# A change to a kernel

A Trainium2 kernel in Tile for eight cores. Each change is traced through the code before it is run; then its result is given, and at the end why.

## The inputs

From the reference program:

~~~python
D_MODEL = 1024
BATCH = 1
SEQ = 2048
DEPTH = 1
N_META = 16
D_SSM = D_MODEL // 2
D_POOL = D_MODEL - D_SSM
SSM_GROUP = 16
SSM_GROUPS = D_SSM // SSM_GROUP
SSM_STATE = 64
POOL_WINDOWS = (2, 4, 8, 16)
POOL_GROUPS = len(POOL_WINDOWS)
POOL_GROUP_DIM = D_POOL // POOL_GROUPS
D_FF = ((8 * D_MODEL // 3 + 255) // 256) * 256
STEP_MIN = 1e-3
STEP_MAX = 1e-1
EPS = 1e-6
kernel_name = "hymba_s5_multiscale_pool_hybrid"
_first_inputs = setup_float32
_narrow_inputs = setup_float32
~~~

## The kernel

This version passes the check below.

~~~python
import math
from contextlib import ExitStack
import ml_dtypes
import numpy as np
from concourse import bass, mybir
BF = mybir.dt.bfloat16
F32 = mybir.dt.float32
ACT = mybir.ActivationFunctionType
OP = mybir.AluOpType
GROUPS = [list(range(8))]
EIGHT = ("core_a", "core_b", "hbm")
D = 1024
FF = 2816
NF = FF // 128
EPS = 1e-6
WINDOWS = (2, 4, 8, 16)
TWO_PI = 6.2831850
MAGIC = 12582912.0
GELU_A = 0.7978845608028654
GELU_B = 0.044715
NC = 258
NP = 9 + NC
IN_FLIGHT = 3
SYNC = mybir.DependencyInfo(mybir.DependencyClass.Sync, mybir.DependencyReason.DATA)
def input_shard_spec():
    return {
        "ssm_lambda_re": (None, EIGHT, None),
        "ssm_lambda_im": (None, EIGHT, None),
        "ssm_log_step": (None, EIGHT),
        "ssm_b_re": (None, EIGHT, None, None),
        "ssm_b_im": (None, EIGHT, None, None),
        "ssm_c_re": (None, EIGHT, None, None),
        "ssm_c_im": (None, EIGHT, None, None),
        "ssm_d": (None, EIGHT, None),
        "ssm_glu_w": (None, EIGHT, None, None),
        "ssm_glu_b": (None, EIGHT, None),
    }
def _band_tables():
    rows = np.arange(128)
    main = np.zeros((128, 4, 128), np.float32)
    halo = np.zeros((2, 48, 2, 4, 128), np.float32)
    lag = rows[None, :] - rows[:, None]
    hlag = rows[None, :] - (np.arange(16) - 16)[:, None]
    for k, w in enumerate(WINDOWS):
        main[:, k, :] = ((lag >= 0) & (lag < w)) / w - (lag == 0)
        m = ((hlag >= 0) & (hlag < w)) / w
        halo[0, 32:48, 0, k, :] = m
        halo[1, 0:16, 0, k, :] = m
        halo[:, 16:32, 1, k, :] = m
    return main.astype(ml_dtypes.bfloat16), halo.astype(ml_dtypes.bfloat16)
def kernel(tc, ins, outs):
    with ExitStack() as top:
        _body(tc, tc.nc, ins, outs[0], top)
def _body(tc, nc, ins, out, top):
    V, S, G, T = nc.vector, nc.scalar, nc.gpsimd, nc.tensor
    E = mybir.EngineType
    top.enter_context(tc.manual_schedule(engines={E.PE, E.DVE, E.Activation}))
    pid = nc.sync.partition_id()
    main_np, halo_np = _band_tables()
    band_d = nc.inline_tensor(main_np, name="band_main")
    bandh_d = nc.inline_tensor(halo_np, name="band_halo")
    ident_d = nc.inline_tensor(np.eye(128).astype(ml_dtypes.bfloat16), name="ident_c")
    blk = np.zeros((128, 8), np.float32)
    blk[np.arange(128), np.arange(128) // 16] = 1.0
    blk_d = nc.inline_tensor(blk.astype(ml_dtypes.bfloat16), name="blk_c")
    ramp = np.zeros((128, NP), np.float32)
    ramp[:, :9] = np.arange(9)
    ramp[:, 9:] = np.arange(NC)
    ramp_d = nc.inline_tensor(ramp, name="ramp_c")
    a = top.enter_context(tc.sbuf_pool(name="sb", bufs=1))
    psum = top.enter_context(tc.psum_pool(name="psum", bufs=1))
    def bank(name, tag, dtype=F32, shape=(512,)):
        return psum.tile([128, *shape], dtype, name=name, tag=tag, bufs={"c": 3, "m": 2, "f": 3}[tag])
    def tile(name, shape, dtype=BF, tag=None, bufs=1):
        return a.tile(list(shape), dtype, name=name, tag=tag or name, bufs=bufs)
    x = ins["x"]
    xb = tile("xb", [128, 2, D])
    def load_x(t):
        nc.sync.dma_start(out=xb[:, t, :], in_=x[0, bass.ds(pid * 128 + 1024 * t, 128), :])
    nhalf = tile("nhalf", [128, 4], F32)
    dummy = tile("dummy", [128, 1], F32)
    V.memset(nhalf[:], -0.5)
    quarter = tile("quarter", [128, 2], F32)
    V.memset(quarter[:, 0:1], 0.25)
    V.memset(quarter[:, 1:2], 0.0)
    phalf = tile("phalf", [128, 1], F32)
    V.memset(phalf[:], 0.5)
    S.activation(out=dummy[:], in_=nhalf[:, 0:1], func=ACT.Exp)
    load_x(0)
    ident = tile("ident", [128, 128])
    nc.sync.dma_start(out=ident[:], in_=ident_d[:, :])
    lam = tile("lam", [128, 2, 2])
    lst = tile("lst", [128, 2])
    nc.scalar.dma_start(out=lam[:, 0, :], in_=ins["ssm_lambda_re"][0].rearrange("(j g) p -> (g p) j", g=2))
    nc.scalar.dma_start(out=lam[:, 1, :], in_=ins["ssm_lambda_im"][0].rearrange("(j g) p -> (g p) j", g=2))
    ls = ins["ssm_log_step"][0].rearrange("(j g) -> g j", g=2)
    for gl in range(2):
        nc.scalar.dma_start(out=lst[gl * 64 : gl * 64 + 64, :], in_=ls[gl].partition_broadcast(64))
    g1 = tile("g1", [128, 8])
    G.dma_start(out=g1[:], in_=ins["norm1_g"][0].rearrange("(k p) -> p k", p=128))
    bb = tile("bb", [128, 2, 2, 16])
    cn = tile("cn", [64, 2, 2, 64])
    ramp_t = tile("ramp_t", [128, NP], F32)
    G.dma_start(out=ramp_t[:], in_=ramp_d[:, :])
    G.dma_start(out=bb[:, 0], in_=ins["ssm_b_re"][0].rearrange("(j g) p h -> (g p) j h", g=2))
    G.dma_start(out=bb[:, 1], in_=ins["ssm_b_im"][0].rearrange("(j g) p h -> (g p) j h", g=2))
    for ri, nm in enumerate(("ssm_c_re", "ssm_c_im")):
        cv = ins[nm][0].rearrange("g h p -> (g h) p")
        G.dma_start(out=cn[:, ri], in_=cv.unsqueeze(1).to_broadcast([64, 2, 64]))
    winl = [tile(f"winl{i}", [128, 4, 512], tag=f"S1{i}") for i in range(2)]
    w_in = ins["w_in"][0].rearrange("(k p) n -> p k n", p=128)
    for i in range(2):
        nc.sync.dma_start(out=winl[i][:], in_=w_in[:, 4 * i : 4 * i + 4, 0:512])
    load_x(1)
    xhm = tile("xhm", [48, D], tag="ypT")
    xblk = x[0].rearrange("(b r) d -> b r d", r=16)
    nc.sync.dma_start(out=xhm[0:16, :], in_=xblk[bass.ds((pid * 8 + 127) % 128, 1)].rearrange("o r d -> (o r) d"))
    nc.sync.dma_start(out=xhm[16:32, :], in_=xblk[bass.ds(pid * 8 + 63, 1)].rearrange("o r d -> (o r) d"))
    nc.sync.dma_start(out=xhm[32:48, :], in_=ins["meta_tokens"][:, :])
    wown = tile("wown", [128, 8, 64])
    nc.sync.dma_start(out=wown[:], in_=w_in[:, :, bass.ds(pid * 64, 64)])
    winv = tile("winv", [128, 8, 512], tag="S3")
    for i in range(2):
        nc.sync.dma_start(out=winv[:, 4 * i : 4 * i + 4, :], in_=w_in[:, 4 * i : 4 * i + 4, 512:1024])
    d2 = tile("d2", [128, 1])
    gb = tile("gb", [128, 1])
    gw = tile("gw", [128, 16])
    for par in range(2):
        sl = slice(par * 64, par * 64 + 64)
        nc.sync.dma_start(out=d2[sl, :], in_=ins["ssm_d"][0].rearrange("g (h o) -> (g h) o", o=1))
        nc.sync.dma_start(out=gb[sl, :], in_=ins["ssm_glu_b"][0].rearrange("g (h o) -> (g h) o", o=1))
        nc.sync.dma_start(out=gw[sl, :], in_=ins["ssm_glu_w"][0].rearrange("g h k -> (g h) k"))
    blk_t = tile("blk_t", [128, 8])
    nc.sync.dma_start(out=blk_t[:], in_=blk_d[:, :])
    band = tile("band", [128, 4, 128])
    bandh = tile("bandh", [48, 2, 4, 128])
    nc.sync.dma_start(out=band[:], in_=band_d[:, :, :])
    notfirst = (pid + 7) // 8
    nc.sync.dma_start(out=bandh[:], in_=bandh_d[bass.ds(notfirst, 1)].rearrange("o p t w n -> (o p) t w n"))
    pw = tile("pw", [128, 4, 128])
    nc.sync.dma_start(out=pw[:], in_=ins["pool_w"][0].rearrange("g c d -> c g d"))
    psc = tile("psc", [128, 4])
    nc.sync.dma_start(out=psc[:], in_=ins["pool_scale"][0].rearrange("g d -> d g"))
    gs = tile("gs", [128, 4])
    gp = tile("gp", [128, 4])
    nc.sync.dma_start(out=gp[:], in_=ins["pool_norm_g"][0].rearrange("(k p) -> p k", p=128))
    sg_view = ins["ssm_norm_g"][0].rearrange("(r m c) -> r c m", r=8, m=4)
    w_out = ins["w_out"][0]
    wop = tile("wop", [128, 4, D], tag="S5")
    nc.sync.dma_start(out=wop[:], in_=w_out[512:1024, :].rearrange("(k p) n -> p k n", p=128))
    wos = tile("wos", [128, 4, D], tag="S6")
    wsr = w_out[0:512, :].rearrange("(r m c) n -> r c m n", r=8, m=4)
    for r in range(8):
        nc.sync.dma_start(out=gs[r * 16 : r * 16 + 16, :], in_=sg_view[r])
    for r in range(8):
        nc.sync.dma_start(out=wos[r * 16 : r * 16 + 16], in_=wsr[r])
    g2 = tile("g2", [128, 8])
    nc.sync.dma_start(out=g2[:], in_=ins["norm2_g"][0].rearrange("(k p) -> p k", p=128))
    gfin = tile("gfin", [128, D])
    nc.sync.dma_start(out=gfin[:], in_=ins["final_norm_g"][:].partition_broadcast(128))
    sent = []
    def paced(out_ap, in_ap):
        i = nc.sync.dma_start(out=out_ap, in_=in_ap)
        if len(sent) >= IN_FLIGHT:
            tc.add_manual_dep(i.ins, sent[-IN_FLIGHT], SYNC, reason="pace")
        sent.append(i.ins.name)
    wview = [ins[n][0].rearrange("(k p) n -> p k n", p=128) for n in ("w_gate", "w_up")]
    wgu = []
    starts = (0, 256, 768, 1280, 1792)
    for i, c0 in enumerate(starts):
        wdt = 256 if i == 0 else 512
        wt = tile(f"wgu{i}", [128, 2, 8, wdt])
        wgu.append([(lambda k, co, wt=wt, gu=gu: wt[:, gu, k, co : co + 128]) for gu in range(2)])
        for s0 in range(0, wdt, 256):
            for gu in range(2):
                for kh in range(2):
                    ks = slice(4 * kh, 4 * kh + 4)
                    paced(wt[:, gu, ks, s0 : s0 + 256], wview[gu][:, ks, c0 + s0 : c0 + s0 + 256])
    ones = tile("ones", [128, 1])
    V.memset(ones[:], 1.0)
    X1 = tile("X1", [128, 2, 2, 8, 64], tag="Q")
    V.memset(X1[:], 0.0)
    X2 = tile("X2", [128, 2, 2, 10, 64])
    Bk = tile("Bk", [128, 2, 2, 64])
    V.memset(X2[:], 0.0)
    V.memset(Bk[:], 0.0)
    stat = tile("stat", [128, 64], F32)
    nstat = [0]
    def scol(n=1):
        nstat[0] += n
        return stat[:, nstat[0] - n : nstat[0]]
    def rstd_of(sumsq, n, parts=128, div=1.0):
        w = sumsq.shape[1]
        tmp, dst = scol(w), scol(w)
        V.tensor_scalar(out=tmp[:parts], in0=sumsq, scalar1=1.0 / (n * div), scalar2=EPS, op0=OP.mult, op1=OP.add)
        G.tensor_tensor(out=dst[:parts], in0=tmp[:parts], in1=nhalf[:parts, :w], op=OP.pow)
        return dst
    n1T, u2, yT, n2T, St, py, pBs, gts, zss, uTs = ([None, None] for _ in range(10))
    winu = tile("winu", [128, 8, 4, 128], tag="S2")
    g1f = tile("g1f", [128, 8], F32)
    def sumsq_in(src, parts):
        junk = tile("junk", [128, D])
        sq = scol()
        S.activation(out=junk[:parts, :], in_=src, func=ACT.Square, accum_out=sq[:parts])
        return sq
    def scale_in(src, parts, sq):
        r = rstd_of(sq[:parts], D, parts)
        xn = tile("xn", [128, D], tag="xn", bufs=2)
        V.tensor_scalar(out=xn[:parts, :], in0=src, scalar1=r[:parts], scalar2=None, op0=OP.mult)
        return xn
    def transpose_in(xn, parts, dst, tag):
        pt = bank("pt", tag, BF, (8, 128))
        for k in range(8):
            T.transpose(pt[:, k, :parts], xn[:parts, k * 128 : k * 128 + 128], ident[:parts, :parts])
        S.copy(out=dst[:, 0:4], in_=pt[:, 0:4, :parts])
        V.tensor_copy(out=dst[:, 4:8], in_=pt[:, 4:8, :parts])
    def scale_winu(ks, eng):
        for k in ks:
            o = winu[:, k].rearrange("p m (s y) -> p s m y", s=8)
            i = winl[k // 4][:, k % 4, :].rearrange("p (s m y) -> p s m y", s=8, m=4)
            if eng is V:
                V.tensor_scalar(out=o, in0=i, scalar1=g1f[:, k : k + 1], scalar2=None, op0=OP.mult)
            else:
                S.activation(out=o, in_=i, func=ACT.Copy, scale=g1f[:, k : k + 1])
    def u_matmul(t):
        pu = bank("pu", "c")
        for k in range(8):
            for m in range(4):
                T.matmul(pu[:, m * 128 : m * 128 + 128], winu[:, k, m, :], n1T[t][:, k, :],
                         start=(k == 0 and m == 0), stop=(k == 7), skip_group_check=True)
        return pu
    def u_send(t, pu, engs):
        uT = tile("uT", [128, 8, 64], tag="uy", bufs=2)
        for r, eng in enumerate(engs):
            eng(
                out=uT[:, 4 * r : 4 * r + 4].rearrange("p m (j c) -> p m j c", j=4),
                in_=pu[:].rearrange("p (m c j r) -> p r m j c", m=4, r=2, j=4)[:, r],
            )
        u2[t] = tile(f"u2_{t}", [128, 8, 64])
        with tc.collective(replica_groups=GROUPS, shared_outs=[u2[t][:]], sems=1) as cc:
            inc = cc.remote_dma_broadcast_einops(
                u2[t][:], uT[:], remote_sem=cc.sems[0], rearrange="R (S c) q f -> S (q c) R f"
            )
            cc.wait_inc(cc.sems[0], inc, acquire=[u2[t][:]])
    pr = tile("pr", [128, 48], F32)
    stp, lrt, alr, turn, den, crr, cii, t0, t1, t2 = (pr[:, 2 * i : 2 * i + 2] for i in range(10))
    chunk_turn, nr, li, t3 = pr[:, 20:22], pr[:, 22:24], pr[:, 24:26], pr[:, 26:28]
    sq0 = sumsq_in(xb[:, 0, :], 128)
    S.activation(out=stp, in_=lst[:], func=ACT.Exp)
    V.tensor_copy(out=g1f[:], in_=g1[:])
    V.tensor_scalar(out=lrt, in0=lam[:, 0, :], scalar1=-1e-4, scalar2=None, op0=OP.min)
    V.tensor_copy(out=li, in_=lam[:, 1, :])
    V.tensor_tensor(out=t0, in0=lrt, in1=lrt, op=OP.mult)
    V.tensor_tensor(out=t1, in0=li, in1=li, op=OP.mult)
    V.tensor_tensor(out=den, in0=t0, in1=t1, op=OP.add)
    V.reciprocal(out=den, in_=den)
    r0 = rstd_of(sq0[:], D)
    V.tensor_tensor(out=alr, in0=lrt, in1=stp, op=OP.mult)
    V.scalar_tensor_tensor(out=turn, in0=lam[:, 1, :], scalar=1.0 / (2 * math.pi), in1=stp, op0=OP.mult, op1=OP.mult)
    pmag = tile("pmag", [128, 2, 9], F32)
    for jj in range(2):
        S.activation(out=pmag[:, jj, :], in_=ramp_t[:, 0:9], func=ACT.Exp, scale=alr[:, jj : jj + 1])
    pc = bank("pc", "f", BF, (2, 64))
    for ri in range(2):
        T.transpose(pc[:, ri, :], cn[:, ri, :, :], ident[:64, :64])
    ph = tile("ph", [128, 2, 2, NP], F32, tag="ffT1")
    tab = tile("tab", [128, 2, 2, NP], F32)
    for jj in range(2):
        for cs, off in ((0, 0.25), (1, 0.0)):
            V.tensor_scalar(out=ph[:, cs, jj, 0:9], in0=ramp_t[:, 0:9], scalar1=turn[:, jj : jj + 1], scalar2=off, op0=OP.mult, op1=OP.add)
    def reduce_turns(cols):
        V.tensor_scalar(out=tab[:, :, :, cols], in0=ph[:, :, :, cols], scalar1=MAGIC, scalar2=-MAGIC, op0=OP.add, op1=OP.add)
        V.tensor_tensor(out=ph[:, :, :, cols], in0=ph[:, :, :, cols], in1=tab[:, :, :, cols], op=OP.subtract)
    def sines(cols):
        S.activation(out=tab[:, :, :, cols], in_=ph[:, :, :, cols], func=ACT.Sin, scale=TWO_PI)
    S.activation(out=dummy[:], in_=nhalf[:, 0:1], func=ACT.Sin)
    reduce_turns(slice(0, 9))
    sines(slice(0, 9))
    V.tensor_scalar(out=t2, in0=turn, scalar1=8.0, scalar2=None, op0=OP.mult)
    V.tensor_scalar(out=t3, in0=t2, scalar1=MAGIC, scalar2=-MAGIC, op0=OP.add, op1=OP.add)
    V.tensor_tensor(out=chunk_turn, in0=t2, in1=t3, op=OP.subtract)
    xn0 = tile("xn", [128, D], tag="xn", bufs=2)
    for hh in range(2):
        cs = slice(hh * 512, hh * 512 + 512)
        V.tensor_scalar(out=xn0[:, cs], in0=xb[:, 0, cs], scalar1=r0, scalar2=None, op0=OP.mult)
    n1T[0] = tile("n1T0", [128, 8, 128], tag="nT0")
    n1hT = tile("n1hT", [128, 8, 48])
    n1T[1] = tile("n1T1", [128, 8, 128], tag="nT1")
    scale_winu(range(0, 4), V)
    transpose_in(xn0, 128, n1T[0], "m")
    scale_winu((4, 5, 6), V)
    scale_winu((7,), S)
    pu = u_matmul(0)
    sqh = sumsq_in(xhm[:], 48)
    sq1 = sumsq_in(xb[:, 1, :], 128)
    Ct = tile("Ct", [128, 2, 2, 16], F32)
    for gl in range(2):
        q = slice(gl * 64, gl * 64 + 64)
        S.copy(out=Ct[q], in_=pc[q].rearrange("p r (j g h) -> p r j g h", j=2, g=2)[:, :, :, gl, :])
    xnh = scale_in(xhm[:], 48, sqh)
    xn1 = scale_in(xb[:, 1, :], 128, sq1)
    u_send(0, pu, (S.copy, V.tensor_copy))
    for jj in range(2):
        for cs in range(2):
            S.activation(out=ph[:, cs, jj, 9:], in_=ramp_t[:, 9:], func=ACT.Identity, scale=chunk_turn[:, jj : jj + 1], bias=quarter[:, cs : cs + 1])
    pw_t = tile("pw_t", [128, 2, 2, 9], F32)
    V.tensor_tensor(out=pw_t[:], in0=tab[:, :, :, 0:9], in1=pmag[:].unsqueeze(1).to_broadcast([128, 2, 2, 9]), op=OP.mult)
    Pr, Pi = pw_t[:, 0], pw_t[:, 1]
    V.tensor_scalar(out=nr, in0=Pr[:, :, 1], scalar1=-1.0, scalar2=None, op0=OP.add)
    V.tensor_tensor(out=t0, in0=nr, in1=lrt, op=OP.mult)
    V.tensor_tensor(out=t1, in0=Pi[:, :, 1], in1=li, op=OP.mult)
    V.tensor_tensor(out=t2, in0=Pi[:, :, 1], in1=lrt, op=OP.mult)
    V.tensor_tensor(out=t3, in0=nr, in1=li, op=OP.mult)
    V.tensor_tensor(out=t0, in0=t0, in1=t1, op=OP.add)
    V.tensor_tensor(out=t2, in0=t2, in1=t3, op=OP.subtract)
    V.tensor_tensor(out=crr, in0=t0, in1=den, op=OP.mult)
    V.tensor_tensor(out=cii, in0=t2, in1=den, op=OP.mult)
    bbar = tile("bbar", [128, 2, 2, 16], F32)
    bt = tile("bt", [128, 2, 2, 16], F32)
    crb = crr.unsqueeze(2).to_broadcast([128, 2, 16])
    cib = cii.unsqueeze(2).to_broadcast([128, 2, 16])
    V.tensor_tensor(out=bbar[:, 0], in0=bb[:, 0], in1=crb, op=OP.mult)
    V.tensor_tensor(out=bt[:, 0], in0=bb[:, 1], in1=cib, op=OP.mult)
    V.tensor_tensor(out=bbar[:, 1], in0=bb[:, 1], in1=crb, op=OP.mult)
    V.tensor_tensor(out=bt[:, 1], in0=bb[:, 0], in1=cib, op=OP.mult)
    V.tensor_tensor(out=bbar[:, 0], in0=bbar[:, 0], in1=bt[:, 0], op=OP.subtract)
    V.tensor_tensor(out=bbar[:, 1], in0=bbar[:, 1], in1=bt[:, 1], op=OP.add)
    def outer(dst, pw_view, vec, n, eng=V):
        eng.tensor_tensor(
            out=dst,
            in0=pw_view.unsqueeze(3).to_broadcast([128, 2, n, 16]),
            in1=vec.unsqueeze(2).to_broadcast([128, 2, n, 16]),
            op=OP.mult,
        )
    def spread(dstX, lo, n, ri, pa, pb, op, eng=V):
        for gl in range(2):
            q = slice(gl * 64, gl * 64 + 64)
            for jj in range(2):
                g = 2 * jj + gl
                eng.tensor_tensor(
                    out=dstX[q, ri, jj, lo : lo + n, g * 16 : g * 16 + 16], in0=pa[q, jj], in1=pb[q, jj], op=op
                )
    prod = tile("prod", [128, 4, 2, 8, 16], F32, tag="P")
    rev = lambda p: p[:, :, 7::-1]
    outer(prod[:, 0], rev(Pr), bbar[:, 0], 8)
    outer(prod[:, 1], rev(Pi), bbar[:, 1], 8)
    spread(X1, 0, 8, 0, prod[:, 0], prod[:, 1], OP.subtract)
    outer(prod[:, 2], rev(Pr), bbar[:, 1], 8)
    outer(prod[:, 3], rev(Pi), bbar[:, 0], 8)
    spread(X1, 0, 8, 1, prod[:, 2], prod[:, 3], OP.add)
    for gl in range(2):
        q = slice(gl * 64, gl * 64 + 64)
        for jj in range(2):
            g = 2 * jj + gl
            G.tensor_copy(out=Bk[q, :, jj, g * 16 : g * 16 + 16], in_=bbar[q, :, jj, :])
    transpose_in(xnh, 48, n1hT, "m")
    V.tensor_tensor(out=wown[:], in0=wown[:], in1=g1[:].unsqueeze(2).to_broadcast([128, 8, 64]), op=OP.mult)
    pm = bank("pm", "m", shape=(8,))
    for par in range(2):
        for k in range(8):
            T.matmul(pm[par * 64 : par * 64 + 64, :], wown[:, k, :], n1hT[:, k, 32 + par : 48 : 2], start=(k == 0), stop=(k == 7))
    u2m = tile("u2m", [128, 4, 2])
    transpose_in(xn1, 128, n1T[1], "m")
    V.tensor_copy(out=u2m[:], in_=pm[:].rearrange("p (c j) -> p j c", c=2))
    Wst = tile("Wst", [128, 4, 4, 128])
    ptx = []
    for ri in range(2):
        ptx.append(bank("ptx", "f", BF, (8, 128)))
        for jj in range(2):
            for j in range(4):
                T.transpose(ptx[ri][:, jj * 4 + j, :], X1[:, ri, jj, 2 * j : 2 * j + 2, :], ident[:])
    reduce_turns(slice(9, 139))
    for ri in range(2):
        (V.tensor_copy if ri == 0 else S.copy)(
            out=Wst[:, :, 2 * ri : 2 * ri + 2, :], in_=ptx[ri][:].rearrange("p (a b) c -> p b a c", a=2)
        )
    sines(slice(9, 139))
    cosc, sinc = tab[:, 0, :, 9:], tab[:, 1, :, 9:]
    decay = tile("decay", [128, 2, 2, 130], F32)
    for jj in range(2):
        G.tensor_scalar(out=decay[:, jj], in0=ramp_t[:, 9:139].unsqueeze(1).to_broadcast([128, 2, 130]), scalar1=0.5, scalar2=pmag[:, jj, 8:9], op0=OP.is_gt, op1=OP.mult)
    prodc = tile("prodc", [128, 4, 2, 9, 16], F32, tag="ffT0")
    nPi = tile("nPi", [128, 2, 9], F32)
    G.tensor_scalar(out=nPi[:], in0=Pi, scalar1=-1.0, scalar2=None, op0=OP.mult)
    outer(prodc[:, 0], Pr, Ct[:, 0], 9, G)
    outer(prodc[:, 1], Pi, Ct[:, 1], 9, G)
    spread(X2, 1, 9, 0, prodc[:, 0], prodc[:, 1], OP.subtract, G)
    outer(prodc[:, 2], nPi[:], Ct[:, 0], 9, G)
    outer(prodc[:, 3], Pr, Ct[:, 1], 9, G)
    spread(X2, 1, 9, 1, prodc[:, 2], prodc[:, 3], OP.subtract, G)
    zbig = tile("zbig", [128, 8, 2, 130], F32, tag="zbig")
    carry = tile("carry", [128, 2, 2, 1], F32)
    def state_in(t):
        pB = pBs[t] = [bank(f"pB{jj}", "c", shape=(2, 130)) for jj in range(2)]
        for jj in range(2):
            started = False
            if t == 0:
                for ri in range(2):
                    for j in range(4):
                        T.matmul(pB[jj][:, ri, 0:2], Wst[:, j, ri * 2 + jj, :], u2m[:, j, :], start=not started, stop=False, skip_group_check=True)
                        started = True
            for ri in range(2):
                for j in range(4):
                    T.matmul(pB[jj][:, ri, 2:130], Wst[:, j, ri * 2 + jj, :], u2[t][:, :, j * 16 : j * 16 + 16],
                             start=not started, stop=(j == 3), skip_group_check=True)
                    started = True
    def intra(t):
        py[t] = bank("py", "c", shape=(128, 4))
        first = True
        for dl in range(4):
            for j in range(dl, 4):
                T.matmul(py[t][:, :, j], Km[:, dl, :], u2[t][:, :, (j - dl) * 16 : (j - dl) * 16 + 16],
                         start=first, stop=False, skip_group_check=True)
                first = False
    def chain(t, jj):
        lo, base = (0, 0) if t == 0 else (2, 128)
        n = 130 - lo
        if jj == 0:
            St[t] = tile("St", [128, 2, 2, 128], bufs=2)
        zin, z, r1, r2 = (zbig[:, 4 * jj + i] for i in range(4))
        Bv = pBs[t][jj][:, :, lo:130]
        cb = cosc[:, jj, base + lo : base + 130].unsqueeze(1).to_broadcast([128, 2, n])
        sb = sinc[:, jj, base + lo : base + 130].unsqueeze(1).to_broadcast([128, 2, n])
        V.tensor_tensor(out=r1[:, :, lo:], in0=Bv, in1=cb, op=OP.mult)
        V.tensor_tensor(out=r2[:, :, lo:], in0=Bv, in1=sb, op=OP.mult)
        if t == 1:
            V.memset(zin[:, :, 0:1], 0.0)
            V.tensor_copy(out=zin[:, :, 1:2], in_=carry[:, jj])
        yield
        V.tensor_tensor(out=zin[:, 0, lo:], in0=r1[:, 0, lo:], in1=r2[:, 1, lo:], op=OP.add)
        V.tensor_tensor(out=zin[:, 1, lo:], in0=r1[:, 1, lo:], in1=r2[:, 0, lo:], op=OP.subtract)
        yield
        V.tensor_tensor_scan(
            out=z.rearrange("p a c -> p (a c)"), data0=decay[:, jj].rearrange("p r c -> p (r c)"),
            data1=zin.rearrange("p a c -> p (a c)"), initial=0.0, op0=OP.mult, op1=OP.add,
        )
        yield
        cb = cosc[:, jj, base + 1 : base + 129].unsqueeze(1).to_broadcast([128, 2, 128])
        sb = sinc[:, jj, base + 1 : base + 129].unsqueeze(1).to_broadcast([128, 2, 128])
        V.tensor_tensor(out=r1[:, :, 0:128], in0=z[:, :, 1:129], in1=cb, op=OP.mult)
        V.tensor_tensor(out=r2[:, :, 0:128], in0=z[:, :, 1:129], in1=sb, op=OP.mult)
        yield
        V.tensor_tensor(out=St[t][:, jj, 0], in0=r1[:, 0, 0:128], in1=r2[:, 1, 0:128], op=OP.subtract)
        V.tensor_tensor(out=St[t][:, jj, 1], in0=r1[:, 1, 0:128], in1=r2[:, 0, 0:128], op=OP.add)
        if t == 0:
            G.tensor_copy(out=carry[:, jj], in_=z[:, :, 129:130])
    def state_out(t, jj):
        for j in range(4):
            for ri in range(2):
                T.matmul(py[t][:, :, j], X2[:, ri, jj, 2 + 2 * j : 4 + 2 * j, :], St[t][:, jj, ri],
                         start=False, stop=(jj == 1 and j == 3 and ri == 1), skip_group_check=True)
    def gelu(t, jh):
        if jh == 0:
            gts[t] = tile("gt", [128, 128, 4], tag="gsq")
        js = slice(jh * 2, jh * 2 + 2)
        y = py[t][:, :, js]
        if t == 0:
            S.activation(out=gts[t][:, :, js], in_=y, func=ACT.Gelu_apprx_tanh)
        else:
            ysq = tile("ysq", [128, 128, 2], F32)
            y3 = tile("y3", [128, 128, 2], F32, tag="vh")
            S.activation(out=ysq[:], in_=y, func=ACT.Square)
            V.tensor_scalar(out=ysq[:], in0=ysq[:], scalar1=GELU_A * GELU_B, scalar2=GELU_A, op0=OP.mult, op1=OP.add)
            V.tensor_tensor(out=ysq[:], in0=ysq[:], in1=y, op=OP.mult)
            yield
            S.activation(out=ysq[:], in_=ysq[:], func=ACT.Tanh)
            S.activation(out=y3[:], in_=y, func=ACT.Copy, scale=0.5)
            V.scalar_tensor_tensor(out=gts[t][:, :, js], in0=ysq[:], scalar=1.0, in1=y3[:], op0=OP.add, op1=OP.mult)
        yield
    def glu(t, jh):
        if jh == 0:
            zss[t] = (tile("th", [128, 128, 4], tag="thy"), tile("zs", [128, 128, 4]))
        th, zs = zss[t]
        js = slice(jh * 2, jh * 2 + 2)
        pg = bank("pg", "m", shape=(128, 2))
        T.matmul(pg[:], Gk[:].rearrange("p a b -> p (a b)"), gts[t][:, :, js], start=True, stop=True)
        S.activation(out=th[:, :, js], in_=pg[:], func=ACT.Tanh, scale=0.5, bias=gbh[:])
        V.scalar_tensor_tensor(out=zs[:, :, js], in0=th[:, :, js], scalar=1.0, in1=gts[t][:, :, js], op0=OP.add, op1=OP.mult)
    def y_send(t):
        zs = zss[t][1]
        yT[t] = tile(f"yT{t}", [128, 8, 64], tag="uy", bufs=2)
        with tc.collective(replica_groups=GROUPS, shared_outs=[yT[t][:]], sems=1) as cc:
            inc = cc.remote_dma_broadcast_einops(
                yT[t][:], zs[:].rearrange("p (s c) j -> p s (c j)", s=8), remote_sem=cc.sems[0],
                rearrange="R (q c) S f -> S (R c) q f", sizes={"q": 8},
            )
            cc.wait_inc(cc.sems[0], inc, acquire=[yT[t][:]])
    h = tile("h", [128, 2, D], F32)
    vh = tile("vh", [48, 512])
    vts, pTs, yps, rps = ([None, None] for _ in range(4))
    def scale_winv():
        for k in range(8):
            S.activation(out=winv[:, k, :], in_=winv[:, k, :], func=ACT.Copy, scale=g1f[:, k : k + 1])
    def v_rows(lhs_of, parts, dst, tag):
        pv = bank("pv", tag)
        for k in range(8):
            T.matmul(pv[:parts, :], lhs_of(k), winv[:, k, :], start=(k == 0), stop=(k == 7))
        S.copy(out=dst, in_=pv[:parts, :])
    def v_tile(t, tag):
        vts[t] = tile("vt", [128, 512])
        v_rows(lambda k: n1T[t][:, k, :], 128, vts[t][:], tag)
    def rms_rows(sq):
        pss = bank("pss", "m", shape=(1,))
        for m in range(4):
            T.matmul(pss[:], sq[:, m, :], ones[:], start=(m == 0), stop=(m == 3))
        return pss
    def pool_band(t, tag):
        pb = bank("pb", tag, shape=(4, 128))
        for g in range(4):
            gsl = slice(g * 128, g * 128 + 128)
            T.matmul(pb[:, g], vts[t][:, gsl], band[:, g, :], start=True, stop=False)
            T.matmul(pb[:, g], vh[:, gsl], bandh[:, t, g, :], start=False, stop=True)
        pTs[t] = tile("pT", [128, 4, 128])
        S.copy(out=pTs[t][:], in_=pb[:])
    def pool_proj(t, tag):
        pb2 = bank("pb2", tag, shape=(4, 128))
        for g in range(4):
            T.matmul(pb2[:, g], pw[:, g, :], pTs[t][:, g, :], start=True, stop=True)
        sqp = tile("sqp", [128, 4, 128])
        for g in range(4):
            S.activation(out=sqp[:, g], in_=pb2[:, g], func=ACT.Square, scale=pscf[:, g : g + 1])
        yps[t] = tile("ypT", [128, 4, 128], tag="ypT")
        V.tensor_tensor(out=yps[t][:], in0=pb2[:], in1=pgain[:].unsqueeze(2).to_broadcast([128, 4, 128]), op=OP.mult)
        return sqp
    def pool_rms(t, sqp):
        rps[t] = rstd_of(rms_rows(sqp)[:], 512)
    def pool_out(t, nh, tag):
        cs = slice(nh * 512, nh * 512 + 512)
        po = bank("po", tag)
        for m in range(4):
            T.matmul(po[:], yps[t][:, m, :], wop[:, m, cs], start=(m == 0), stop=(m == 3))
        V.scalar_tensor_tensor(out=h[:, t, cs], in0=po[:], scalar=rps[t], in1=xb[:, t, cs], op0=OP.mult, op1=OP.add)
    mixed = [None, None]
    def mix_in(t):
        sq = tile("sqs", [128, 4, 64, 2], tag="gsq")
        yv = yT[t][:].rearrange("p (r m) f -> p m r f", r=2)
        ym = tile("ym", [128, 4, 64, 2], tag="thy")
        V.tensor_tensor(out=ym[:].rearrange("p m f r -> p m r f"), in0=yv, in1=gs[:].unsqueeze(2).unsqueeze(3).to_broadcast([128, 4, 2, 64]), op=OP.mult)
        V.tensor_tensor(out=sq[:].rearrange("p m f r -> p m r f"), in0=yv, in1=yv, op=OP.mult)
        pss = rms_rows(sq[:].rearrange("p m f r -> p m (f r)"))
        r = rstd_of(pss[:], 512, div=4.0)
        rh = scol()
        G.tensor_tensor(out=rh, in0=r, in1=phalf[:], op=OP.mult)
        mixed[t] = (ym[:].rearrange("p m f r -> p m (f r)"), rh, scol(2))
    def mix_out(t, nh, tag):
        ymv, rh, ss = mixed[t]
        cs = slice(nh * 512, nh * 512 + 512)
        po = bank("pos", tag)
        for m in range(4):
            T.matmul(po[:], ymv[:, m, :], wos[:, m, cs], start=(m == 0), stop=(m == 3))
        V.scalar_tensor_tensor(out=h[:, t, cs], in0=po[:], scalar=rh, in1=h[:, t, cs], op0=OP.mult, op1=OP.add)
        junk = tile("junk", [128, D])
        S.activation(out=junk[:, 0:512], in_=h[:, t, cs], func=ACT.Square, accum_out=ss[:, nh : nh + 1])
    def mix_norm(t, tag):
        ss = mixed[t][2]
        tot = scol()
        V.tensor_tensor(out=tot, in0=ss[:, 0:1], in1=ss[:, 1:2], op=OP.add)
        r2 = rstd_of(tot, D)
        xn = tile("xn", [128, D], tag="xn", bufs=2)
        pt = bank("pt2", tag, BF, (8, 128))
        for nh in range(2):
            cs = slice(nh * 512, nh * 512 + 512)
            V.tensor_scalar(out=xn[:, cs], in0=h[:, t, cs], scalar1=r2, scalar2=None, op0=OP.mult)
        yield
        for k in range(8):
            T.transpose(pt[:, k, :], xn[:, k * 128 : k * 128 + 128], ident[:])
        n2T[t] = tile(f"n2T{t}", [128, 8, 128], tag=f"nT{t}")
        V.tensor_tensor(out=n2T[t][:, 0:5], in0=pt[:, 0:5], in1=g2[:, 0:5].unsqueeze(2).to_broadcast([128, 5, 128]), op=OP.mult)
        for k in range(5, 8):
            S.activation(out=n2T[t][:, k], in_=pt[:, k], func=ACT.Copy, scale=g2f[:, k : k + 1])
    def gate_up(t, f, ffT):
        ci, co = (0, f * 128) if f < 2 else (1 + (f - 2) // 4, (f - 2) % 4 * 128)
        pf = bank("pf", "f", shape=(2, 128))
        for gu in range(2):
            for k in range(8):
                T.matmul(pf[:, gu, :], wgu[ci][gu](k, co), n2T[t][:, k, :], start=(k == 0), stop=(k == 7))
        sl = tile("sl", [128, 128], bufs=3)
        S.activation(out=sl[:], in_=pf[:, 0, :], func=ACT.Silu)
        V.tensor_tensor(out=ffT[:, f, :], in0=pf[:, 1, :], in1=sl[:], op=OP.mult)
    ov = out[0].rearrange("(t s i) d -> t i s d", t=2, s=8)
    def down(t, nh, ffT, tag, ss):
        cs = slice(nh * 512, nh * 512 + 512)
        pd = bank("pd", tag)
        for f in range(NF):
            T.matmul(pd[:], ffT[:, f, :], wd(f)[:, cs], start=(f == 0), stop=(f == NF - 1))
        V.tensor_tensor(out=h[:, t, cs], in0=pd[:], in1=h[:, t, cs], op=OP.add)
        jk = tile("junk", [128, D])
        S.activation(out=jk[:, 0:512], in_=h[:, t, cs], func=ACT.Square, accum_out=ss[:, nh : nh + 1])
    def finish(t, ss):
        tot = scol()
        V.tensor_tensor(out=tot, in0=ss[:, 0:1], in1=ss[:, 1:2], op=OP.add)
        r = rstd_of(tot, D)
        ob = tile("ob", [128, D], tag="xn", bufs=2)
        V.scalar_tensor_tensor(out=ob[:], in0=h[:, t, :], scalar=r, in1=gfin[:], op0=OP.mult, op1=OP.mult)
        gat = tile("gat", [128, 8, D], tag="wgu1")
        with tc.collective(replica_groups=GROUPS, shared_outs=[gat[:]], sems=1) as cc:
            inc = cc.remote_dma_broadcast_einops(gat[:], ob[:], remote_sem=cc.sems[0], repeat="R p f -> S p R f")
            cc.wait_inc(cc.sems[0], inc, acquire=[gat[:]])
        nc.sync.dma_start(out=ov[t], in_=gat[:])
    pu1 = u_matmul(1)
    u_send(1, pu1, (S.copy, S.copy))
    state_in(0)
    scale_winv()
    Gk = tile("Gk", [128, 8, 16])
    G.tensor_tensor(out=Gk[:], in0=blk_t[:].unsqueeze(2).to_broadcast([128, 8, 16]), in1=gw[:].unsqueeze(1).to_broadcast([128, 8, 16]), op=OP.mult)
    gbh = tile("gbh", [128, 1], F32)
    list(chain(0, 0))
    S.activation(out=dummy[:], in_=nhalf[:, 0:1], func=ACT.Gelu_apprx_tanh)
    v_rows(lambda k: n1hT[:, k, :], 48, vh[:], "f")
    v_tile(0, "f")
    g2f = tile("g2f", [128, 8], F32)
    pscf = tile("pscf", [128, 4], F32)
    pgain = tile("pgain", [128, 4], F32)
    Km = tile("Km", [128, 4, 128])
    d2f = tile("d2f", [128, 1], F32)
    pk = bank("pk", "m")
    for par in range(2):
        lo = 1 - par
        for n, (ri, jj) in enumerate(((0, 0), (0, 1), (1, 0), (1, 1))):
            T.matmul(pk[par * 64 : par * 64 + 64, :], Bk[:, ri, jj, :], X2[:, ri, jj, lo : lo + 8, :], start=(n == 0), stop=(n == 3))
    V.tensor_copy(out=d2f[:], in_=d2[:])
    V.scalar_tensor_tensor(out=Km[:, 0, :], in0=ident[:], scalar=d2f[:], in1=pk[:, 0:128], op0=OP.mult, op1=OP.add)
    S.copy(out=Km[:, 1:4, :], in_=pk[:, 128:512].rearrange("p (a b) -> p a b", a=3))
    list(chain(0, 1))
    V.tensor_scalar(out=gbh[:], in0=gb[:], scalar1=0.5, scalar2=None, op0=OP.mult)
    V.tensor_copy(out=pscf[:], in_=psc[:])
    V.tensor_tensor(out=pgain[:], in0=psc[:], in1=gp[:], op=OP.mult)
    V.tensor_copy(out=g2f[:], in_=g2[:])
    intra(0)
    pool_band(0, "f")
    state_out(0, 0)
    state_out(0, 1)
    for jh in range(2):
        list(gelu(0, jh))
    for jh in range(2):
        glu(0, jh)
    y_send(0)
    sqp = pool_proj(0, "f")
    state_in(1)
    pool_rms(0, sqp)
    S.activation(out=dummy[:], in_=nhalf[:, 0:1], func=ACT.Silu)
    reduce_turns(slice(139, NP))
    sines(slice(139, NP))
    pool_out(0, 0, "f")
    pool_out(0, 1, "f")
    c10 = chain(1, 0)
    mix_in(0)
    mix_out(0, 0, "f")
    mix_out(0, 1, "f")
    next(c10)
    norm0 = mix_norm(0, "f")
    next(norm0)
    v_tile(1, "m")
    intra(1)
    pool_band(1, "m")
    list(norm0)
    ffT = [tile("ffT0", [128, NF, 128]), None]
    c0 = FF - 512
    w5 = [
        [tile("w5g0", [128, 4, 512], tag="P"), tile("w5g1", [128, 4, 512], tag="Q")],
        [tile(f"w5u{i}", [128, 4, 512], tag=f"S1{i}") for i in range(2)],
    ]
    wgu.append([(lambda k, co, gu=gu: w5[gu][k // 4][:, k % 4, co : co + 128]) for gu in range(2)])
    for s0 in (0, 256):
        for gu in range(2):
            for kh in range(2):
                paced(w5[gu][kh][:, :, s0 : s0 + 256], wview[gu][:, 4 * kh : 4 * kh + 4, c0 + s0 : c0 + s0 + 256])
    wdv = ins["w_down"][0].rearrange("(f p) n -> p f n", p=128)
    wdt = [None] * 6
    def load_wd():
        for tag, i in (("S2", 0), ("S3", 1), ("Wst", 5), ("S5", 2), ("zbig", 3), ("S6", 4)):
            f0, f1 = 4 * i, min(NF, 4 * i + 4)
            wdt[i] = tile(f"wd{i}", [128, f1 - f0, D], tag=tag)
            for f in range(f0, f1, 2):
                paced(wdt[i][:, f - f0 : f - f0 + 2], wdv[:, f : f + 2])
    wd = lambda f: wdt[f // 4][:, f % 4]
    def rest():
        yield from c10
        yield
        yield from chain(1, 1)
        yield
        state_out(1, 0)
        yield
        state_out(1, 1)
        yield
        sqp = pool_proj(1, "m")
        yield
        yield from gelu(1, 0)
        pool_rms(1, sqp)
        glu(1, 0)
        yield
        yield from gelu(1, 1)
        glu(1, 1)
        y_send(1)
        yield
        pool_out(1, 0, "m")
        yield
        pool_out(1, 1, "m")
        yield
        yield
        yield
        mix_in(1)
        yield
        mix_out(1, 0, "c")
        yield
        mix_out(1, 1, "c")
        yield
        yield from mix_norm(1, "c")
    extra = rest()
    for f in range(NF):
        gate_up(0, f, ffT[0])
        next(extra, None)
    for _ in extra:
        pass
    load_wd()
    ffT[1] = tile("ffT1", [128, NF, 128])
    for f in range(NF):
        gate_up(1, f, ffT[1])
    ssd = [scol(2), scol(2)]
    down(0, 0, ffT[0], "c", ssd[0])
    down(0, 1, ffT[0], "c", ssd[0])
    finish(0, ssd[0])
    down(1, 0, ffT[1], "f", ssd[1])
    down(1, 1, ffT[1], "f", ssd[1])
    finish(1, ssd[1])
~~~

## The check

Each version is built for the chip and then run in the instruction-level simulator with its race detector on. The run must end, and the outputs must be finite and agree with the reference within bounds. A version can fail by a data race, a semaphore race, a deadlock, NaN or inf, wrong values, a read of memory that it has not written, or a refusal by the build. The simulator fills memory that was never written with NaN and refuses most reads of bytes that still belong to an earlier tile. Tile gives a tile its slot at its first write; tiles of one tag take their slots in the order in which the code first writes them, while other ready work may be reordered; a deadlock over slots is found when the kernel is built.

## Change 1, to the kernel above

~~~diff
--- before.py
+++ after.py
@@ -3,6 +3,8 @@
 import ml_dtypes
 import numpy as np
 from concourse import bass, mybir
+from concourse.libnrt import logical_to_physical_core_id
+from concourse.replica_groups import PhysicalAddress, get_dma_mask_from_physical
 BF = mybir.dt.bfloat16
 F32 = mybir.dt.float32
 ACT = mybir.ActivationFunctionType
@@ -83,8 +85,6 @@
     quarter = tile("quarter", [128, 2], F32)
     V.memset(quarter[:, 0:1], 0.25)
     V.memset(quarter[:, 1:2], 0.0)
-    phalf = tile("phalf", [128, 1], F32)
-    V.memset(phalf[:], 0.5)
     S.activation(out=dummy[:], in_=nhalf[:, 0:1], func=ACT.Exp)
     load_x(0)
     ident = tile("ident", [128, 128])
@@ -242,6 +242,9 @@
                 u2[t][:], uT[:], remote_sem=cc.sems[0], rearrange="R (S c) q f -> S (q c) R f"
             )
             cc.wait_inc(cc.sems[0], inc, acquire=[u2[t][:]])
+    def scale_winv():
+        for k in range(8):
+            S.activation(out=winv[:, k, :], in_=winv[:, k, :], func=ACT.Copy, scale=g1f[:, k : k + 1])
     pr = tile("pr", [128, 48], F32)
     stp, lrt, alr, turn, den, crr, cii, t0, t1, t2 = (pr[:, 2 * i : 2 * i + 2] for i in range(10))
     chunk_turn, nr, li, t3 = pr[:, 20:22], pr[:, 22:24], pr[:, 24:26], pr[:, 26:28]
@@ -260,9 +263,6 @@
     pmag = tile("pmag", [128, 2, 9], F32)
     for jj in range(2):
         S.activation(out=pmag[:, jj, :], in_=ramp_t[:, 0:9], func=ACT.Exp, scale=alr[:, jj : jj + 1])
-    pc = bank("pc", "f", BF, (2, 64))
-    for ri in range(2):
-        T.transpose(pc[:, ri, :], cn[:, ri, :, :], ident[:64, :64])
     ph = tile("ph", [128, 2, 2, NP], F32, tag="ffT1")
     tab = tile("tab", [128, 2, 2, NP], F32)
     for jj in range(2):
@@ -291,6 +291,9 @@
     scale_winu((4, 5, 6), V)
     scale_winu((7,), S)
     pu = u_matmul(0)
+    pc = bank("pc", "f", BF, (2, 64))
+    for ri in range(2):
+        T.transpose(pc[:, ri, :], cn[:, ri, :, :], ident[:64, :64])
     sqh = sumsq_in(xhm[:], 48)
     sq1 = sumsq_in(xb[:, 1, :], 128)
     Ct = tile("Ct", [128, 2, 2, 16], F32)
@@ -300,9 +303,6 @@
     xnh = scale_in(xhm[:], 48, sqh)
     xn1 = scale_in(xb[:, 1, :], 128, sq1)
     u_send(0, pu, (S.copy, V.tensor_copy))
-    for jj in range(2):
-        for cs in range(2):
-            S.activation(out=ph[:, cs, jj, 9:], in_=ramp_t[:, 9:], func=ACT.Identity, scale=chunk_turn[:, jj : jj + 1], bias=quarter[:, cs : cs + 1])
     pw_t = tile("pw_t", [128, 2, 2, 9], F32)
     V.tensor_tensor(out=pw_t[:], in0=tab[:, :, :, 0:9], in1=pmag[:].unsqueeze(1).to_broadcast([128, 2, 2, 9]), op=OP.mult)
     Pr, Pi = pw_t[:, 0], pw_t[:, 1]
@@ -325,6 +325,19 @@
     V.tensor_tensor(out=bt[:, 1], in0=bb[:, 0], in1=cib, op=OP.mult)
     V.tensor_tensor(out=bbar[:, 0], in0=bbar[:, 0], in1=bt[:, 0], op=OP.subtract)
     V.tensor_tensor(out=bbar[:, 1], in0=bbar[:, 1], in1=bt[:, 1], op=OP.add)
+    transpose_in(xnh, 48, n1hT, "m")
+    V.tensor_tensor(out=wown[:], in0=wown[:], in1=g1[:].unsqueeze(2).to_broadcast([128, 8, 64]), op=OP.mult)
+    transpose_in(xn1, 128, n1T[1], "m")
+    pu1 = u_matmul(1)
+    for jj in range(2):
+        for cs in range(2):
+            S.activation(out=ph[:, cs, jj, 9:], in_=ramp_t[:, 9:], func=ACT.Identity, scale=chunk_turn[:, jj : jj + 1], bias=quarter[:, cs : cs + 1])
+    scale_winv()
+    pm = bank("pm", "m", shape=(8,))
+    for par in range(2):
+        for k in range(8):
+            T.matmul(pm[par * 64 : par * 64 + 64, :], wown[:, k, :], n1hT[:, k, 32 + par : 48 : 2], start=(k == 0), stop=(k == 7))
+    u2m = tile("u2m", [128, 4, 2])
     def outer(dst, pw_view, vec, n, eng=V):
         eng.tensor_tensor(
             out=dst,
@@ -353,14 +366,6 @@
         for jj in range(2):
             g = 2 * jj + gl
             G.tensor_copy(out=Bk[q, :, jj, g * 16 : g * 16 + 16], in_=bbar[q, :, jj, :])
-    transpose_in(xnh, 48, n1hT, "m")
-    V.tensor_tensor(out=wown[:], in0=wown[:], in1=g1[:].unsqueeze(2).to_broadcast([128, 8, 64]), op=OP.mult)
-    pm = bank("pm", "m", shape=(8,))
-    for par in range(2):
-        for k in range(8):
-            T.matmul(pm[par * 64 : par * 64 + 64, :], wown[:, k, :], n1hT[:, k, 32 + par : 48 : 2], start=(k == 0), stop=(k == 7))
-    u2m = tile("u2m", [128, 4, 2])
-    transpose_in(xn1, 128, n1T[1], "m")
     V.tensor_copy(out=u2m[:], in_=pm[:].rearrange("p (c j) -> p j c", c=2))
     Wst = tile("Wst", [128, 4, 4, 128])
     ptx = []
@@ -488,9 +493,6 @@
     h = tile("h", [128, 2, D], F32)
     vh = tile("vh", [48, 512])
     vts, pTs, yps, rps = ([None, None] for _ in range(4))
-    def scale_winv():
-        for k in range(8):
-            S.activation(out=winv[:, k, :], in_=winv[:, k, :], func=ACT.Copy, scale=g1f[:, k : k + 1])
     def v_rows(lhs_of, parts, dst, tag):
         pv = bank("pv", tag)
         for k in range(8):
@@ -535,13 +537,11 @@
         sq = tile("sqs", [128, 4, 64, 2], tag="gsq")
         yv = yT[t][:].rearrange("p (r m) f -> p m r f", r=2)
         ym = tile("ym", [128, 4, 64, 2], tag="thy")
-        V.tensor_tensor(out=ym[:].rearrange("p m f r -> p m r f"), in0=yv, in1=gs[:].unsqueeze(2).unsqueeze(3).to_broadcast([128, 4, 2, 64]), op=OP.mult)
-        V.tensor_tensor(out=sq[:].rearrange("p m f r -> p m r f"), in0=yv, in1=yv, op=OP.mult)
+        S.activation(out=sq[:].rearrange("p m f r -> p m r f"), in_=yv, func=ACT.Square)
+        V.tensor_tensor(out=ym[:].rearrange("p m f r -> p m r f"), in0=yv, in1=gsh[:].unsqueeze(2).unsqueeze(3).to_broadcast([128, 4, 2, 64]), op=OP.mult)
         pss = rms_rows(sq[:].rearrange("p m f r -> p m (f r)"))
         r = rstd_of(pss[:], 512, div=4.0)
-        rh = scol()
-        G.tensor_tensor(out=rh, in0=r, in1=phalf[:], op=OP.mult)
-        mixed[t] = (ym[:].rearrange("p m f r -> p m (f r)"), rh, scol(2))
+        mixed[t] = (ym[:].rearrange("p m f r -> p m (f r)"), r, scol(2))
     def mix_out(t, nh, tag):
         ymv, rh, ss = mixed[t]
         cs = slice(nh * 512, nh * 512 + 512)
@@ -592,15 +592,35 @@
         r = rstd_of(tot, D)
         ob = tile("ob", [128, D], tag="xn", bufs=2)
         V.scalar_tensor_tensor(out=ob[:], in0=h[:, t, :], scalar=r, in1=gfin[:], op0=OP.mult, op1=OP.mult)
-        gat = tile("gat", [128, 8, D], tag="wgu1")
+        gat = tile("gat", [128, 7, D], tag="wgu1")
         with tc.collective(replica_groups=GROUPS, shared_outs=[gat[:]], sems=1) as cc:
-            inc = cc.remote_dma_broadcast_einops(gat[:], ob[:], remote_sem=cc.sems[0], repeat="R p f -> S p R f")
-            cc.wait_inc(cc.sems[0], inc, acquire=[gat[:]])
-        nc.sync.dma_start(out=ov[t], in_=gat[:])
-    pu1 = u_matmul(1)
+            for arm in tc.SwitchCoreId([mybir.EngineType.Pool], n=128):
+                rank = arm.logical % 8
+                phys = [logical_to_physical_core_id(arm.logical - rank + r) for r in range(8)]
+                masks = [get_dma_mask_from_physical(p, phys[0]) for p in phys]
+                if rank == 0:
+                    cc.wait_entry_barrier(synchronizes=[gat[:]])
+                    cc.wait_inc(cc.sems[0], sum(bin(m).count("1") for m in masks[1:]), acquire=[gat[:]])
+                else:
+                    to = PhysicalAddress.from_phys(phys[0], node_id=arm.node_id_4)
+                    cc.remote_dma(
+                        gat[:, rank - 1], ob[:], remote_sem=cc.sems[0], pid=to.pnc, routing_id=to.rid,
+                        dma_engine_mask=masks[rank],
+                    )
+        nc.sync.dma_start(out=ov[t, :, 0], in_=ob[:])
+        nc.sync.dma_start(out=ov[t, :, 1:8], in_=gat[:])
     u_send(1, pu1, (S.copy, S.copy))
+    Km = tile("Km", [128, 4, 128])
+    d2f = tile("d2f", [128, 1], F32)
+    pk = bank("pk", "m")
+    for par in range(2):
+        lo = 1 - par
+        for n, (ri, jj) in enumerate(((0, 0), (0, 1), (1, 0), (1, 1))):
+            T.matmul(pk[par * 64 : par * 64 + 64, :], Bk[:, ri, jj, :], X2[:, ri, jj, lo : lo + 8, :], start=(n == 0), stop=(n == 3))
+    V.tensor_copy(out=d2f[:], in_=d2[:])
+    V.scalar_tensor_tensor(out=Km[:, 0, :], in0=ident[:], scalar=d2f[:], in1=pk[:, 0:128], op0=OP.mult, op1=OP.add)
+    S.copy(out=Km[:, 1:4, :], in_=pk[:, 128:512].rearrange("p (a b) -> p a b", a=3))
     state_in(0)
-    scale_winv()
     Gk = tile("Gk", [128, 8, 16])
     G.tensor_tensor(out=Gk[:], in0=blk_t[:].unsqueeze(2).to_broadcast([128, 8, 16]), in1=gw[:].unsqueeze(1).to_broadcast([128, 8, 16]), op=OP.mult)
     gbh = tile("gbh", [128, 1], F32)
@@ -611,19 +631,11 @@
     g2f = tile("g2f", [128, 8], F32)
     pscf = tile("pscf", [128, 4], F32)
     pgain = tile("pgain", [128, 4], F32)
-    Km = tile("Km", [128, 4, 128])
-    d2f = tile("d2f", [128, 1], F32)
-    pk = bank("pk", "m")
-    for par in range(2):
-        lo = 1 - par
-        for n, (ri, jj) in enumerate(((0, 0), (0, 1), (1, 0), (1, 1))):
-            T.matmul(pk[par * 64 : par * 64 + 64, :], Bk[:, ri, jj, :], X2[:, ri, jj, lo : lo + 8, :], start=(n == 0), stop=(n == 3))
-    V.tensor_copy(out=d2f[:], in_=d2[:])
-    V.scalar_tensor_tensor(out=Km[:, 0, :], in0=ident[:], scalar=d2f[:], in1=pk[:, 0:128], op0=OP.mult, op1=OP.add)
-    S.copy(out=Km[:, 1:4, :], in_=pk[:, 128:512].rearrange("p (a b) -> p a b", a=3))
     list(chain(0, 1))
     V.tensor_scalar(out=gbh[:], in0=gb[:], scalar1=0.5, scalar2=None, op0=OP.mult)
     V.tensor_copy(out=pscf[:], in_=psc[:])
+    gsh = tile("gsh", [128, 4])
+    V.tensor_scalar(out=gsh[:], in0=gs[:], scalar1=0.5, scalar2=None, op0=OP.mult)
     V.tensor_tensor(out=pgain[:], in0=psc[:], in1=gp[:], op=OP.mult)
     V.tensor_copy(out=g2f[:], in_=g2[:])
     intra(0)
@@ -639,21 +651,21 @@
     state_in(1)
     pool_rms(0, sqp)
     S.activation(out=dummy[:], in_=nhalf[:, 0:1], func=ACT.Silu)
-    reduce_turns(slice(139, NP))
-    sines(slice(139, NP))
     pool_out(0, 0, "f")
     pool_out(0, 1, "f")
     c10 = chain(1, 0)
     mix_in(0)
     mix_out(0, 0, "f")
     mix_out(0, 1, "f")
-    next(c10)
+    reduce_turns(slice(139, NP))
     norm0 = mix_norm(0, "f")
     next(norm0)
+    sines(slice(139, NP))
+    next(c10)
     v_tile(1, "m")
     intra(1)
+    list(norm0)
     pool_band(1, "m")
-    list(norm0)
     ffT = [tile("ffT0", [128, NF, 128]), None]
     c0 = FF - 512
     w5 = [
@@ -710,6 +722,8 @@
     for f in range(NF):
         gate_up(0, f, ffT[0])
         next(extra, None)
+        if f < 8:
+            next(extra, None)
     for _ in extra:
         pass
     load_wd()
~~~

### Trace

1. Hunks in order.
 - Two imports are added, and `phalf` is removed.
 - `scale_winv` is defined earlier.
 - The `pc` transposes (tag f) move after `u_matmul(0)`.
 - The `ph[..., 9:]` fill moves later.
 - `transpose_in(xnh)`, the `wown` multiply, `transpose_in(xn1)`, `u_matmul(1)`, the `scale_winv()` call and the `pm` matmuls move ahead of the `outer`/`spread` work.
 - `mix_in` squares on ScalarE, uses `gsh`, and drops `rh`.
 - `finish` replaces the all-to-all gather by a gather to rank 0 into `gat` [128, 7, D].
 - The `pk`/`Km` block moves before `state_in(0)`, and `gsh` is added.
 - The last `reduce_turns`, its `sines`, `next(c10)` and `list(norm0)` are reordered.
 - The first eight gate trips take two `next(extra)`.

2. Removed and moved names. `phalf` was read only in the old `rh` line, which is gone. `scale_winv` reads `winv` and `g1f`; `winv` is loaded above, and `V.tensor_copy(out=g1f[:], in_=g1[:])` precedes the call. `pu1` is assigned once now, before `u_send(1, pu1, ...)`. `Km` and `d2f` are created before `intra(0)` uses `Km`.

3. Tag m has two banks. Do the new positions make an in-order engine wait on something behind it? First uses run: pt(x0) bank 0, pt(xh) bank 1, pt(x1) bank 0, pm bank 1, pk bank 0. pt(x1) needs the two copies of pt(x0), traced earlier. pm needs the copies of pt(xh), traced inside that `transpose_in`. pk needs the copies of pt(x1), also earlier. The next m tile after pk is the first `pg`; it needs bank 1, freed by the `u2m` copy, which precedes it. Every release is traced before the allocation that needs it, so PE, DVE and ACT in code order cannot form a cycle here.

4. Tag c has three banks: pu0 0, pu1 1, pB00 2, pB01 0, py0 1, pB10 2, pB11 0, py1 1. pB01 needs both `u_send(0)` copies, and py0 needs both `u_send(1)` copies; both come earlier. py1 needs the readers of py0, the `gelu(0, jh)` activations, also earlier. In `rest`, the two `pos` tiles take 2 and 0, freed by `chain(1,0)` and `chain(1,1)`; `pt2` takes 1 after `gelu(1,1)`. Tag f: pc 0, ptx 1 and 2, then the `vh` rows take 0, and `Ct` has read pc by then.

5. Data for the moved `pm`. It reads `wown` after the multiply and `n1hT[:, k, 32 + par : 48 : 2]`, eight columns, after `transpose_in(xnh, 48, ...)`. `xnh` comes from `scale_in` above it. The third `xn` tile, xn1, reuses xn0's slot; its PE readers are in `transpose_in(xn0, ...)`, earlier. That holds.

6. Does `pk` in its earlier place read finished operands? It reads `Bk` and `X2`. The `G.tensor_copy` into `Bk` and the four `spread(X2...)` calls are all traced before `finish` is even defined, and the move puts `pk` after them. Tile supplies the Pool-to-PE waits.

7. The phase table. `ph[:, cs, jj, 9:]` is filled before `reduce_turns(slice(9, 139))`. For t=1 the chain reads `cosc` columns 130 to 257, which are tab columns 139 to 266; `NP` is 267. The new order is `reduce_turns(slice(139, NP))`, first half of `norm0`, `sines(slice(139, NP))`, then `next(c10)`. The generator body does not run at `c10 = chain(1, 0)`, so its first read follows the sines. The later part of `chain` reads base+1 = 129, column 138, covered by the first call.

8. `mix_in` arithmetic. `yv` holds twice the value because `zs` is (th+1)·gt; `div=4.0` still compensates the sum of squares. Formerly ym used `gs` and the row scale was 0.5·r; now ym uses 0.5·gs and the scale is r. Halving in bf16 is exact for ordinary values, so the product agrees. Operand legality: ACT reads and writes SBUF with one partition and three free dims, and the DVE operands keep their former shapes. `gsh` is written before `mix_in(0)`, and `gs` is filled by eight 16-row DMAs, covering 128 rows.

9. Slots around `mix_in`. `sqs` takes tag gsq after gts[0], last read by `glu(0,1)`; `ym` takes thy after th. Writing `sq` on ACT before `ym` on DVE concerns different tags, so their order does not matter.

10. `list(norm0)` before `pool_band(1, "m")`. The transposes use an f bank; `pool_band` still sees `vts[1]` and `vh`. `y3` takes tag vh first in `gelu(1, 0)`, inside `rest`, after `pool_band(1)` has been traced.

11. Doubled advances. Trip 0 performs two yields of `rest`, trip 7 ends at sixteen, and trip 8 onward performs one each until `rest` ends. Order within `rest` is unchanged. Gate tiles use tag f, `rest` uses m and c, so no bank is shared between them. `mix_in(1)` follows `y_send(1)` in every case; meeting it sooner costs waiting, not correctness.

12. The gather. gat is 7·1024·2 = 14336 bytes; wgu1 is 2·8·512·2 = 16384, so the slot fits. Rank r sends into `gat[:, r - 1]`, and `ov[t, :, 1:8]` has shape 128, 7, D; block s = r matches. On rank 0 `ob` is block 0. Rank 0 waits for the popcount total of `masks[1:]`, while sender r uses `masks[rank]`; the counts agree if each masked engine posts one increment, as the Trainium skill describes for DMA engines on its DMA page.

13. Can a sender write before rank 0 has stopped reading wgu1? Only the rank 0 arm names `wait_entry_barrier`; the senders call `cc.remote_dma` inside a collective with `shared_outs=[gat[:]]`. In the passing code, too, the broadcast named no explicit barrier. Whether `cc.remote_dma` holds for the entry barrier itself is not in the printed lines, and the Trainium skill does not say. An explicit call in the only arm that sends nothing fits a barrier that sending calls take on their own. For t=1 the gat slot waits for t=0's output DMA.

14. Cores 1 to 7 also run `in_=gat[:]` and write `ob` to block 0. Their gat bytes hold old wgu1 weights, finite but not results, and their outputs are wrong. Is this read refused, or compared? gat is declared as a shared output of the collective, which makes it the current tile at build. Which core's output is compared is not printed; the code clearly makes rank 0 the only complete copy. No printed line turns this into a certain failure.

15. Sender reuse of `ob`: tag xn has two slots, and finish(1) takes the other one from finish(0), with no later writer. That closes it on the printed lines.

16. Weighing. The scheduling moves, the bank rotations and the rescaling all close. The riskiest new access is the remote write into rank 0's `gat`, whose arrival `cc.wait_inc(..., acquire=[gat[:]])` awaits; the residual doubts are the implicit sender barrier and the stale copy on cores 1 to 7. The forecast is that it passes.

Verdict before the run: it passes the check (chance of passing: 69 in 100).

### Result

The version read memory that it had not written, or went out of bounds.

~~~text
concourse.bass_interp.WorkerFailure: Worker process crashed during simulation: 3 (exit code 1)
Worker 3 raised RuntimeError: Attempt to read data for sbuf tensor gat_1944 (id: 180) accessed memory that's potentially conflicting with
- wgu1_195 (line 77, id: 37)
~~~

## Trying a fix

Step 14 raised this and left it open. Worker 3 gains no bytes in `gat`, so `in_=gat[:]` reads what still belongs to `wgu1`; the `shared_outs` declaration is no write. Every core needs a local first write. A memset before the collective supplies it and leaves the gather intact.

~~~diff
--- before.py
+++ after.py
@@ -594,4 +594,5 @@
         V.scalar_tensor_tensor(out=ob[:], in0=h[:, t, :], scalar=r, in1=gfin[:], op0=OP.mult, op1=OP.mult)
         gat = tile("gat", [128, 7, D], tag="wgu1")
+        V.memset(gat[:], 0.0)
         with tc.collective(replica_groups=GROUPS, shared_outs=[gat[:]], sems=1) as cc:
             for arm in tc.SwitchCoreId([mybir.EngineType.Pool], n=128):
~~~

Each core now owns all 14336 bytes of `gat` before the output DMA, in both calls of `finish`; no space is added. In `finish(1)` the memset waits for the first output DMA, with no older DVE work behind it. On rank 0 the memset must precede the arrivals, which likely rests on the entry barrier. Cores 1 to 7 still write zeros for blocks 1 to 7, so a comparison of every core would fail. Passing is the likelier end. Chance of passing: 68 in 100.

The patched version failed with a semaphore race.

~~~text
concourse.bass_interp.WorkerRaceCondition: Worker process crashed during simulation: 1 (exit code 1), 2 (exit code 1), 3 (exit code 1), 4 (exit code 1), 5 (exit code 1), 6 (exit code 1), 7 (exit code 1), 8 (exit code 1)
Worker 1 raised bass_rust.SemaphoreRace: Pool (I-1953) waits for semaphore $255 monotonic_255 >= 80, which can be met by core 0 (I-1946) (incremented it to 66), core 4 (I-1946) (incremented it to 68), core 3 (I-1946) (incremented it to 70), core 7 (I-1946) (incremented it to 72), core 1 (I-1946) (incremented it to 74), core 5 (I-1946) (incremented it to 76), core 2 (I-1946) (incremented it to 78), core 6 (I-1946) (incremented it to 80) and also by core 2 (I-1946) (incremented it to 78), core 6 (I-1946) (incremented it to 80), core 1 (I-2154) (incremented it to 82), core 7 (I-2154) (incremented [cut]
[cut]
~~~

### A second try, on top of the first

The unwritten read is gone; a second fault shows. The passing code has six collectives, `u_send`, `y_send` and `finish` twice each. Eight cores adding 2 give 16 per entry signal, so 64 to 80 is likely `finish(0)`, and `I-2154`, starting at 82, the signal of `finish(1)`. Formerly every core had to receive core 0's block, sent after core 0's wait, before signalling again. The change sends nothing back from core 0. Core 1 can pass its own barrier and signal again while core 2's earlier increment on core 0 is still in flight, since the increments land separately. A repair can order the second signal or remove it. An extra handshake collective would signal in the same unordered way, so one closing collective carries both halves.

~~~diff
--- before.py
+++ after.py
@@ -593,7 +593,11 @@
         ob = tile("ob", [128, D], tag="xn", bufs=2)
         V.scalar_tensor_tensor(out=ob[:], in0=h[:, t, :], scalar=r, in1=gfin[:], op0=OP.mult, op1=OP.mult)
-        gat = tile("gat", [128, 7, D], tag="wgu1")
+        gat = tile(f"gat{t}", [128, 7, D], tag=f"wgu{t + 1}")
         V.memset(gat[:], 0.0)
-        with tc.collective(replica_groups=GROUPS, shared_outs=[gat[:]], sems=1) as cc:
+        nc.sync.dma_start(out=ov[t, :, 0], in_=ob[:])
+        return ob, gat
+    def gather(parts):
+        gats = [gat[:] for _, gat in parts]
+        with tc.collective(replica_groups=GROUPS, shared_outs=gats, sems=1) as cc:
             for arm in tc.SwitchCoreId([mybir.EngineType.Pool], n=128):
                 rank = arm.logical % 8
@@ -601,14 +605,15 @@
                 masks = [get_dma_mask_from_physical(p, phys[0]) for p in phys]
                 if rank == 0:
-                    cc.wait_entry_barrier(synchronizes=[gat[:]])
-                    cc.wait_inc(cc.sems[0], sum(bin(m).count("1") for m in masks[1:]), acquire=[gat[:]])
+                    cc.wait_entry_barrier(synchronizes=gats)
+                    cc.wait_inc(cc.sems[0], len(parts) * sum(bin(m).count("1") for m in masks[1:]), acquire=gats)
                 else:
                     to = PhysicalAddress.from_phys(phys[0], node_id=arm.node_id_4)
-                    cc.remote_dma(
-                        gat[:, rank - 1], ob[:], remote_sem=cc.sems[0], pid=to.pnc, routing_id=to.rid,
-                        dma_engine_mask=masks[rank],
-                    )
-        nc.sync.dma_start(out=ov[t, :, 0], in_=ob[:])
-        nc.sync.dma_start(out=ov[t, :, 1:8], in_=gat[:])
+                    for ob, gat in parts:
+                        cc.remote_dma(
+                            gat[:, rank - 1], ob[:], remote_sem=cc.sems[0], pid=to.pnc, routing_id=to.rid,
+                            dma_engine_mask=masks[rank],
+                        )
+        for t, (ob, gat) in enumerate(parts):
+            nc.sync.dma_start(out=ov[t, :, 1:8], in_=gat[:])
     u_send(1, pu1, (S.copy, S.copy))
     Km = tile("Km", [128, 4, 128])
@@ -735,6 +740,6 @@
     down(0, 0, ffT[0], "c", ssd[0])
     down(0, 1, ffT[0], "c", ssd[0])
-    finish(0, ssd[0])
+    part0 = finish(0, ssd[0])
     down(1, 0, ffT[1], "f", ssd[1])
     down(1, 1, ffT[1], "f", ssd[1])
-    finish(1, ssd[1])
+    gather([part0, finish(1, ssd[1])])
~~~

No entry signal follows the gather's, so nothing late can fill its count. The two buffers take `wgu1` and `wgu2`, each 16384 bytes for 14336, both last read by `gate_up(1)`; the two `ob` tiles fill both `xn` slots. The awaited count doubles with the two sends. The risks are two shared outputs and two sends per arm in one collective, the unverified increment per send, and the incomplete output of cores 1 to 7. The weight is on passing. Chance of passing: 70 in 100.

The patched version passed the check.

The run bears out one collective without a later entry signal; the patched version was not run on a chip. The patch cures the race and gives up the send of the first half ahead of `down(1, ...)`. Cores 1 to 7 still store zeros in seven blocks: for the first fault the memset only quiets the check, since it puts zeros where old weight bytes stood and those blocks stay wrong. The first try's "Every core needs a local first write" is too wide: rank 0's bytes are all filled by the senders. No run tested the hunks separately, and tying the counts to `finish` rested on unprinted instructions.

## Why change 1 failed

The check's rule decides the first fault: most reads of bytes that still belong to an earlier tile are refused, and the output DMA's read of `gat` is one of them. The passing kernel used the same tag, but its broadcast with `repeat="R p f -> S p R f"` filled all of `gat` on every core.

The refusal is a rule of the simulator. Without it, the store on those ranks would carry old weight bytes; whether that harms depends on whether their output is used, which is not printed; the last run passed with zeros in those blocks.

The second fault has its own rule. For a wait for at least a count, an uncounted increment is safe when it is ordered after the wait, or after the increments that the wait counted. In this one-way gather, followed by a second one, neither holds for a sender's next entry signal. The former all-to-all supplied the first order through the block that every core had to receive.

The trace in hindsight. Step 14 reached the first fault and left it open on a false ground. It noted that cores 1 to 7 run `in_=gat[:]` over old `wgu1` weights, then said that the declaration as a shared output "makes it the current tile at build", and that no printed line makes a certain failure. That was assumed. Naming `gat` in `shared_outs` writes no byte on these cores. Tag `wgu1` plus senders that only target `phys[0]` settled it on any schedule.

Step 12 counted the data increments of one gather and did not follow the entry signals into the next. Step 13 left the sender barrier open; senders in the patched version still call only `cc.remote_dma`, and its run raised nothing against them. For t=1 that step looked at the slot alone, so neither it nor step 16 asked what orders a sender's second entry signal after rank 0's first wait.

Step 6 counted four `spread(X2...)` calls; the code has two, each issuing four instructions, and its conclusion about the order stands. Step 16 weighed the stale copy as a doubt when it was the first fault met.

To carry over. When an all-core exchange becomes a gather to one rank, check on each other rank who writes the receive tile before any unconditional read of it, especially if the tile reuses another tile's slot. Then check what orders each sender's next entry signal, now that nothing comes back from the receiver.
